# A change to a kernel

A Trainium2 kernel in raw Bass. Each change is traced through the code before it is run; then its result is given, and at the end why.

## The inputs

From the reference program:

~~~python
D_MODEL = 1024
BATCH = 1
SEQ = 512
DEPTH = 2
GRID_W = 64
CTX_LEN = 256
HEAD_DIM = 64
ROPE_BASE = 10000.0
EPS = 1e-6
NEG_INF = -1e30
ATTN_SCALE = HEAD_DIM ** -0.5
Q_BLOCK = 128
CHUNK = 128
A_GROUPS = 4
A_GROUP_DIM = 128
A_WIDTH = A_GROUPS * A_GROUP_DIM
B_HEADS = 4
B_QK_WIDTH = 2 * B_HEADS * HEAD_DIM
B_V_DIM = 2 * HEAD_DIM
B_V_WIDTH = B_HEADS * B_V_DIM
KV_START = 2 * A_WIDTH + B_QK_WIDTH
EVEN_IN = 2 * A_WIDTH + 2 * B_QK_WIDTH + B_V_WIDTH
EVEN_OUT = A_WIDTH + B_V_WIDTH
C_HEADS = 16
C_KV_HEADS = 4
C_GROUP = C_HEADS // C_KV_HEADS
WINDOW = 128
C_Q_WIDTH = C_HEADS * HEAD_DIM
C_KV_WIDTH = C_KV_HEADS * HEAD_DIM
C_IN = C_Q_WIDTH + 2 * C_KV_WIDTH
FFN_HIDDEN = ((8 * D_MODEL + 3 * 256 - 1) // (3 * 256)) * 256
N_EVEN = (DEPTH + 1) // 2
N_ODD = DEPTH // 2
ALPHA = (2 * DEPTH) ** 0.25
BETA = (8 * DEPTH) ** -0.25
LN_EPS = 1e-6
D_FF = ((math.ceil(8 * D_MODEL / 3) + 255) // 256) * 256
RWKV_HEAD = 64
D_A = 3 * D_MODEL // 4
H_A = D_A // RWKV_HEAD
def setup_inputs(seed=0):
    out = dict(first_inputs(seed))
    for name, value in second_inputs(seed + 1).items():
        if name != "x":
            out[name + "_2"] = value
    return out
def setup_inputs(seed=0):
    import zlib
    import numpy as np
    out = dict(_drawn_inputs(seed))
    spreads = {}
    factors = {'norm1_g': 8.0,
     'norm2_g': 6.718,
     'sgu_b': 3.604,
     'diff_lq1': 200.0,
     'diff_lk1': 4.423,
     'diff_lq2': 4.447,
     'diff_subln_g': 8.0,
     'odd_sink': 8.0,
     'final_g': 2.812,
     'ctx_2': 14.806,
     'ada_b_2': 5.44,
     'ev_w2_2': 8.0,
     'ev_a0_2': 8.0,
     'ev_a2_2': 6.339,
     'ev_k_k_2': 170.932,
     'ev_k_a_2': 6.936,
     'ev_r_k_2': 3.054,
     'ev_lnx_g_2': 200.0,
     'ev_lnx_b_2': 200.0,
     'ev_pool_scale_2': 37.187,
     'od_rpb_2': 64.0}
    for name, (base, spread) in spreads.items():
        noise = np.random.default_rng([zlib.crc32(name.encode()), seed]).standard_normal(out[name].shape)
        drawn = base * np.exp(spread * noise) if base else spread * noise
        out[name] = __import__('jax').numpy.asarray(drawn.astype(out[name].dtype))
    for name, factor in factors.items():
        out[name] = (out[name] * factor).astype(out[name].dtype)
    return out
~~~

## The kernel

This version passes the check below. Parts that the changes do not touch are left out, as marked.

~~~python
import math
from contextlib import ExitStack
import concourse.bass as bass
from concourse import mybir
F32 = mybir.dt.float32
F32R = mybir.dt.float32r
ALU = mybir.AluOpType
ACT = mybir.ActivationFunctionType
AX = mybir.AxisListType
P = 128
D = 1024
KC = D // P
LAT, CTX = 512, 256
TOK = LAT + CTX
# ... lines 15 to 75 left out
class Feed:
# ... lines 77 to 83 left out
        for _, n, pattern in plan:
# ... lines 85 to 87 left out
    def count(self, stage, j):
        _, _, pattern = self.plan[stage]
        slot = pattern[j][0]
        before = self.base[stage][slot] + sum(1 for e in pattern[:j] if e[0] == slot)
        return slot, before, sum(1 for e in pattern if e[0] == slot)
    def issue(self, sp, stage, i, ahead=None, only=None):
        for j, (slot, src, mul, off) in enumerate(self.plan[stage][2]):
            if only is not None and j != only:
                continue
            slot, before, per = self.count(stage, j)
# ... lines 98 to 119 left out
    def wait(self, pe, i, j):
        slot, before, per = self.count(self.at, j)
        pe.wait_ge(self.landed[slot], 16 * per * i + 16 * (before + 1))
        return slot
    def done(self, matmul, j):
        matmul.then_inc(self.used[self.count(self.at, j)[0]], 1)
    def wait_done(self, eng, i, j):
        slot, before, per = self.count(self.at, j)
        eng.wait_ge(self.used[slot], per * i + before + 1)
class Split:
    def __init__(self, k, st, slots, width=KC * P):
# ... lines 131 to 138 left out
    def write_high(self, act, i, j, base=0):
        feed = self.k.feed
        slot, before, per = feed.count(feed.at, j)
# ... lines 142 to 145 left out
    def write_low(self, pool, i, j, base=0):
        feed = self.k.feed
        slot, before, per = feed.count(feed.at, j)
# ... lines 149 to 152 left out
    def wait(self, pe, i, j):
        feed = self.k.feed
        slot, before, per = feed.count(feed.at, j)
# ... lines 156 to 159 left out
    def products_of(self, pe, dst, weights, values, first=True, last=True):
# ... lines 161 to 164 left out
class ModulationProducts:
# ... lines 166 to 193 left out
    def turn(self, pe, bank, at, rows, n):
        return pe.matmul(bank[:, bass.ds(at, 2)], rows[:, n * P:(n + 1) * P], self.pick[:, :], start=True, stop=True)
class SideModulation:
    def __init__(self, k, st, names, groups=6 * D // 512, bank=6, at=0):
# ... lines 198 to 201 left out
        self.bank, self.acc = k.ps[:, bank, at:at + 8 * groups], k.ps[:, 7, :]
# ... lines 203 to 234 left out
    def turn(self, pe, group):
# ... lines 236 to 238 left out
        for n in range(4):
            mm = self.products.turn(pe, self.bank, 8 * group + 2 * n, self.rows, n)
        mm.then_inc(self.turned, 1)
    def finish(self, dve, dst, bias):
        dve.wait_ge(self.turned, self.groups)
        both = self.bank.rearrange("p (n s) -> p n s", s=2)
# ... lines 245 to 250 left out
def program(nc, io, out):
# ... lines 252 to 255 left out
    with ExitStack() as ctx:
# ... lines 257 to 262 left out
        k.ones = sb("ones", [P, P])
        k.eps = sb("eps", [P, 2])
        k.ps = ctx.enter_context(nc.psum_tensor("ps", [P, 8, 512], F32))
# ... lines 266 to 283 left out
        with mixer(k, True, TOK, (4, TOK, 4, 512)):
# ... lines 285 to 290 left out
        with channel_mixer(k):
            feed_forward(k, TOK, 5, True, lambda st: rms_stream(k, st, TOK, "ffn", 0), ("c", "cc"), col(k, "ada_b", 48, 48))
        with mixer(k, True, 0, (8, LAT, 2, 256)):
            project_in(k, "window_in", WINDOW_WORK, 6, LAT, rope=True,
                       stream=lambda st: rms_stream(k, st, TOK, "mixer", 1, bank=4))
# ... lines 296 to 299 left out
        with channel_mixer(k):
            feed_forward(k, LAT, 5, True, lambda st: rms_stream(k, st, LAT, "ffn", 1), ("c2", "cc2"), col(k, "ada_b2", 0, 48))
        with mixer(k, True, TOK, lora=True):
# ... lines 303 to 308 left out
        project_out(k, TOK, 2, False, restore=True)
        with channel_mixer(k):
            feed_forward(k, TOK, 5, False, lambda st: layer_stream(k, st, TOK, "ffn", 0), ("c2", "cc2"), col(k, "ada_b2", 48, 48))
        with mixer(k, True, 0, (8, LAT + 64, 8, 1024)):
            project_in(k, "neighbour_in", NEIGHBOUR_WORK, 5, LAT, more=lambda sp: load_column_mask(k, sp),
                       stream=lambda st: layer_stream(k, st, TOK, "mixer", 1, by_columns=True, bank=4, r=3, root_stays=True,
                                                      squares=k.v[:, 0:3, :].rearrange("p t w -> p (t w)").rearrange("p (c t) -> p c t", c=4)))
# ... lines 316 to 323 left out
class mixer:
# ... lines 325 to 344 left out
class channel_mixer(mixer):
# ... lines 346 to 350 left out
def stream_buffers(k, stack, split):
    new = lambda name, dt: stack.enter_context(k.nc.sbuf_tensor(f"{name}{k.stage_no}", [P, KC, TOK], dt))
    k.split = split
    k.hn = (new("hn_high", F32R), new("hn_low", F32R)) if split else new("hn", F32)
def entry_tiles(work):
    return [tile for kind, tiles, *_ in work for tile in tiles]
# ... lines 357 to 386 left out
        out(io["od_out"]), *ffn(io["ffn_g3"], io["ffn_u3"], io["ffn_d3"]),
    ]
def side_plan(io):
    late = ("late", 8, [(s, io["ada0"], 4, 16 + s) for s in range(SIDE)])
    return [late] + [part for w in ("ada1", "ada2", "ada3") for h in range(2) for part in (
        ("first", 1, [(s % SIDE, io[w], 0, 24 * h + s) for s in range(4)]),
        ("up", HALF // 2, [(s % SIDE, io[w], 4, 24 * h + 4 + s) for s in range(4)]))]
def col(k, name, at=0, n=1):
    a = COL[name][0] + at
    return k.small[:, a:a + n]
def region(k, r, n=TOK):
    return k.psf[:, 1024 * r:1024 * r + n]
def load_inputs(k):
    with Stage(k, "load") as st:
        @st.block.sync
        def _(sp):
            for dst, src in ((k.small[:, :], k.io["small"]), (k.h[:, :, :], k.io["h0"])):
                sp.dma_start(dst, src).then_inc(k.setup_sem, 16)
            k.feed.issue(sp, 0, 0, ahead=True)
            sp.wait_ge(k.setup_sem, 32)
        @st.block.vector
        def _(dve):
            dve.memset(k.ones[:, :], 1.0)
            dve.memset(k.eps[:, 0:1], EPS)
            dve.memset(k.eps[:, 1:2], GN_EPS)
def store(k, out):
    with Stage(k, "store") as st:
        @st.block.sync
        def _(sp):
            sp.dma_start(out, k.h[:, :, 0:LAT]).then_inc(k.out_sem, 16)
            sp.wait_ge(k.out_sem, 16)
def modulation(k, c, cc, bias):
    feed = k.feed
    GROUPS = 4
    with ExitStack() as k.tmp, Stage(k, "modulation") as st:
        products = ModulationProducts(k, st, (c, cc))
# ... lines 423 to 429 stand in the diff
        def _(sp):
            products.load(sp)
            feed.program(sp)
        @st.block.gpsimd
        def _(pool):
            st.clear_last(pool)
        @st.block.scalar
        def _(act):
            products.scalar(act)
            act.sem_inc(loaded, KC)
            for c in range(KC):
                sums.scalar(act, c)
            norm.scalar(act)
        @st.block.tensor
        def _(pe):
            def turn(g):
                pe.wait_ge(rows_copied, g + 1)
                for n in range(4):
                    mm = products.turn(pe, outs, 8 * g + 2 * n, rows[:, g % 2, :], n)
                mm.then_inc(turned, 1)
            pe.wait_ge(products.vec_ready, 1)
            for g in range(GROUPS):
                if g >= 2:
                    pe.wait_ge(rows_copied, g - 1)
                for j in range(RING):
                    slot = feed.wait(pe, g, j)
                    for c_ in range(KC):
                        mm = products.product(pe, acc[:, g % 2, j * P:(j + 1) * P], c_, k.ring[:, slot, c_ * P:(c_ + 1) * P])
                    feed.done(mm, j)
                if g == 1:
                    pe.wait_ge(products.pick_ready, 1)
                if g > 0:
                    turn(g - 1)
                if g < 2:
                    for c_ in range(4 * g, 4 * g + 4):
                        sums.tensor(pe, c_)
# ... lines 466 to 480 left out
            both = outs.rearrange("p (n s) -> p n s", s=2)
            for s in range(2):
                dve.tensor_tensor(k.mod[:, 0:4 * GROUPS, s], both[:, :, s], col(k, bias, 0, 4 * GROUPS), ALU.add)
    feed.at += 1
def pad_bias(k, sp, zeros):
    sp.dma_start(k.padded.rearrange("(p r) c -> p r c", p=120),
                 zeros[0:120, 0:PADW].unsqueeze(1).to_broadcast([120, 2, PADW])).then_inc(k.bias_sem, 16)
    sp.wait_ge(k.bias_sem, 16)
    left = GRID_W - 16
    sp.dma_start(k.padded[:, left:left + DCOL], k.io["rpb"]).then_inc(k.bias_sem, 16)
    sp.wait_ge(k.bias_sem, 32)
def place_bias(k, sp, c):
    left = GRID_W - 16
    padded = k.padded.rearrange("(h r) c -> h r c", h=16)
    for half in range(2):
        for r in range(8):
            dst = k.bias_table[:, half, r, c, :, :]
            sp.dma_start(dst, padded[:, 7 - r:15 - r, left + 7 - 8 * half - c:left + 39 - 8 * half - c]).then_inc(k.bias_sem, 16)
def quarter_sums(k, pe, bank, values, q, first, last):
    for i in range(4):
        mm = pe.matmul(k.ps[32 * i:32 * i + 32, bank, 0:q], k.ones[:, 0:32], values[:, q * i:q * (i + 1)], start=first, stop=last)
    return mm
class StreamSums:
    def __init__(self, k, st, tokens, bank, updated, base, squares=None):
        self.k, self.tokens, self.bank, self.updated, self.base, self.sq = k, tokens, bank, updated, base, squares
        self.squared, self.summed = st.sem("stream_squared"), st.sem("stream_summed")
    def scalar(self, act, c):
        act.wait_ge(self.updated, self.base + c + 1)
        if c >= len(self.sq):
            act.wait_ge(self.summed, c - len(self.sq) + 1)
        act.activation(self.sq[c % len(self.sq)], self.k.h[:, c, 0:self.tokens], ACT.Square).then_inc(self.squared, 1)
    def tensor(self, pe, c):
        if self.sq:
            pe.wait_ge(self.squared, c + 1)
            values = self.sq[c % len(self.sq)]
        else:
# ... lines 517 to 522 stand in the diff
        self.pick, self.picks_ready = st.sb("pick", [P, 4, P], F32R), st.sem("picks_ready")
        self.factor = st.sb("factor", [P, self.q])
        self.high, self.low = st.sb("factor_high", [P, self.q], F32R), st.sb("factor_low", [P, self.q], F32R)
    def build(self, act):
        act.activation(self.pick[:, :, :], self.k.ones[:, :].unsqueeze(1).to_broadcast([P, 4, P]), ACT.Copy, scale=0.0)
        act.drain()
        for i in range(4):
            rows = slice(32 * i, 32 * i + 32)
            ins = act.activation(self.pick[rows, i, :], self.k.ones[rows, :], ACT.Copy, scale=1.0 / 32)
        ins.then_inc(self.picks_ready, 1)
    def add(self, pe, bank, values, first, last):
        return quarter_sums(self.k, pe, bank, values, self.q, first, last)
    def total(self, bank):
        return self.k.ps[:, bank, 0:self.q]
    def split(self, dve):
        dve.drain()
        dve.tensor_scalar(self.high[:, :], self.factor[:, :], 1.0, None, ALU.mult)
        dve.drain()
        return dve.tensor_tensor(self.low[:, :], self.factor[:, :], self.high[:, :].bitcast(F32), ALU.subtract)
    def spread(self, pe, dst):
        pe.wait_ge(self.picks_ready, 1)
        for i in range(4):
            edges = [self.q * i] + [e for e in (512,) if self.q * i < e < self.q * (i + 1)] + [self.q * (i + 1)]
            for a, b in zip(edges, edges[1:]):
                cols = slice(a - self.q * i, b - self.q * i)
                pe.matmul(dst[:, a:b], self.pick[:, i, :], self.high[:, cols], start=True, stop=False)
                mm = pe.matmul(dst[:, a:b], self.pick[:, i, :], self.low[:, cols], start=False, stop=True)
        return mm
def by_groups(x):
# ... lines 552 to 559 stand in the diff
        self.sums = None if rooted else TokenSums(k, st, self.normed)
        self.sq = st.sb("norm_sq", [P, 4, TOK]) if squares is None else squares
        self.gains, self.shifts = st.sb("norm_gains", [P, KC, 2]), st.sb("norm_shifts", [P, KC, 2])
        self.bank, self.root = bank, region(k, r, self.normed)
        self.squared, self.summed = st.sem("norm_squared"), st.sem("norm_summed")
        self.var_ready, self.root_ready = st.sem("norm_var_ready"), st.sem("norm_root_ready")
        self.split_ready, self.spread, self.scaled = st.sem("norm_root_split"), st.sem("norm_root_spread"), st.sem("norm_stream_scaled")
        self.high_ready, self.low_ready, self.low_pool = st.sem("norm_stream_high"), st.sem("norm_stream_low"), st.sem("norm_low_pool")
        self.by_pool = () if by_columns else (2, 4, 6)
        if offset is not None:
            self.mean_split, self.mean_spread = st.sem("norm_mean_split"), st.sem("norm_mean_spread")
            self.centred = st.sem("norm_centred")
        if kept:
            self.kept_root = self.root if root_stays else st.sb("kept_root", [P, self.normed])[:, :]
            self.keeps = st.sb("kept", [P, 2, KC])
            self.root_stays, self.keep_done = root_stays, st.sem("norm_stream_kept")
        if context:
            self.landed = st.sem("norm_context_landed")
    def load(self, sp):
        if self.context:
            sp.dma_start(self.k.h[:, :, LAT:TOK], self.k.io["ctx2"]).then_inc(self.landed, 16)
    def wait(self, pe, c):
        if c in self.by_pool:
            pe.wait_ge(self.low_pool, self.by_pool.index(c) + 1)
        else:
            pe.wait_ge(self.low_ready, c + 1 - sum(1 for e in self.by_pool if e < c))
    def after_split(self, pool):
        pool.wait_ge(self.split_ready, 1)
    def gpsimd(self, pool, only=None):
        k, n = self.k, self.tokens
        for c in self.by_pool if only is None else (only,):
            pool.wait_ge(self.high_ready, c + 1)
            pool.tensor_tensor(k.hn[1][:, c, 0:n], self.sq[:, c % 4, 0:n], k.hn[0][:, c, 0:n].bitcast(F32),
                               ALU.subtract).then_inc(self.low_pool, 1)
    def tensor(self, pe):
        n = self.normed
        if self.offset is not None:
            pe.wait_ge(self.mean_split, 1)
            self.sums.spread(pe, self.root).then_inc(self.mean_spread, 1)
# ... lines 599 to 604 stand in the diff
        n = self.normed
        for c in range(KC):
            act.wait_ge(self.centred, c + 1)
            if c >= 4:
                act.wait_ge(self.summed, c - 3)
            act.activation(self.sq[:, c % 4, 0:n], self.k.h[:, c, 0:n], ACT.Square).then_inc(self.squared, 1)
    def scalar(self, act):
        if self.offset is not None:
            self.sums.build(act)
            self.squares(act)
        self.roots(act)
        if self.offset is None:
            self.sums.build(act)
    def roots(self, act):
        act.wait_ge(self.var_ready, 1)
        act.activation(self.sums.factor[:, :], self.sums.factor[:, :], ACT.Sqrt).then_inc(self.root_ready, 1)
    def high(self, act, chunks=range(KC)):
        k = self.k
        for c in chunks:
            act.wait_ge(self.scaled, c + 1)
            if self.by_columns and c >= 2:
                act.wait_ge(self.low_ready, c - 1)
            for a, b, s in spans(self.tokens):
                src = self.sq[:, self.slot(c), a:b]
                dst = self.sq[:, 2 + c % 2, a:b] if self.by_columns else src if c in self.by_pool else k.hn[0][:, c, a:b]
                pieces = [(dst, src)]
                if self.by_columns and a == 0:
                    grid, groups = dst.rearrange("p (j r c) -> p j r c", r=8, c=8), by_groups(src)
                    pieces = [(grid[:, 0, :, :], groups[:, 7, :, :]), (grid[:, 1:8, :, :], groups[:, 0:7, :, :])]
                for to, part in pieces:
                    ins = act.activation(to, part, ACT.Identity, bias=self.shifts[:, c, s:s + 1])
            if self.by_columns or c in self.by_pool:
                act.drain()
                slot = 2 + c % 2 if self.by_columns else c % 4
                ins = act.activation(k.hn[0][:, c, 0:self.tokens], self.sq[:, slot, 0:self.tokens], ACT.Copy)
            ins.then_inc(self.high_ready, 1)
    def slot(self, c):
        return c % 2 if self.by_columns else c % 4
    def low(self, dve, c):
        k = self.k
        dve.wait_ge(self.high_ready, c + 1)
        if self.by_columns:
            n = self.tokens
            dve.tensor_tensor(k.hn[1][:, c, 0:n], self.sq[:, 2 + c % 2, 0:n], k.hn[0][:, c, 0:n].bitcast(F32),
                              ALU.subtract).then_inc(self.low_ready, 1)
            return
        for a, b, s in spans(self.tokens):
            ins = dve.scalar_tensor_tensor(out=k.hn[1][:, c, a:b], in0=self.sq[:, c % 4, a:b], scalar=self.shifts[:, c, s:s + 1],
                                           in1=k.hn[0][:, c, a:b].bitcast(F32), op0=ALU.add, op1=ALU.subtract)
        ins.then_inc(self.low_ready, 1)
    def scale(self, dve, c):
# ... lines 656 to 659 left out
        for a, b, s in spans(self.tokens):
# ... lines 661 to 663 left out
            else:
                ins = dve.scalar_tensor_tensor(out=dst, in0=src, scalar=gain, in1=self.root[:, a:b], op0=ALU.mult, op1=ALU.mult)
        ins.then_inc(self.scaled, 1)
    def centre(self, dve):
        n, sums = self.normed, self.sums
        dve.tensor_scalar(sums.factor[:, :], sums.total(self.bank), -1.0 / D, None, ALU.mult)
        sums.split(dve).then_inc(self.mean_split, 1)
        dve.wait_ge(self.mean_spread, 1)
        for c in range(KC):
            dve.tensor_tensor(self.k.h[:, c, 0:n], self.k.h[:, c, 0:n], self.root, ALU.add).then_inc(self.centred, 1)
    def vector(self, dve, weights=None):
# ... lines 675 to 677 left out
        if self.rooted:
# ... lines 679 to 684 left out
    def factor(self, dve, meanwhile=None):
        sums = self.sums
        dve.tensor_scalar(sums.factor[:, :], sums.total(self.bank), 1.0 / D, EPS, ALU.mult, ALU.add).then_inc(self.var_ready, 1)
# ... lines 688 to 709 left out
            dve.tensor_scalar(self.keeps[:, 0, :], self.gain, ALPHA, None, ALU.mult)
            if self.offset is not None:
                dve.tensor_scalar(self.keeps[:, 1, :], self.offset, ALPHA, None, ALU.mult)
    def apply(self, dve):
        dve.drain()
        if self.context:
            dve.wait_ge(self.landed, 16)
        if not self.rooted:
            dve.wait_ge(self.spread, 1)
        self.scale(dve, 0)
        for c in range(1, KC):
            self.scale(dve, c)
            if c - 1 not in self.by_pool:
                self.low(dve, c - 1)
        self.low(dve, KC - 1)
        if self.kept and not self.root_stays:
            dve.tensor_copy(self.kept_root, self.root)
            dve.drain()
    def keep(self, dve):
        k, n = self.k, self.normed
        for c in range(KC):
            dve.scalar_tensor_tensor(out=k.h[:, c, 0:n], in0=k.h[:, c, 0:n], scalar=self.keeps[:, 0, c:c + 1],
                                     in1=self.kept_root, op0=ALU.mult, op1=ALU.mult)
        dve.drain()
        if self.context:
            ins = dve.tensor_scalar(k.h[:, :, n:TOK], k.h[:, :, n:TOK], ALPHA, None, ALU.mult)
        for c in range(KC if self.offset is not None else 0):
            ins = dve.tensor_scalar(k.h[:, c, 0:n], k.h[:, c, 0:n], self.keeps[:, 1, c:c + 1], None, ALU.add)
        ins.then_inc(self.keep_done, 1)
        dve.drain()
def rms_stream(k, st, tokens, which, layer, **more):
    scale_at, shift_at, gain = (1, 0, "norm1") if which == "mixer" else (4, 3, "norm2")
    return NormedStream(k, st, tokens, scale_at, shift_at, col(k, gain, layer * KC, KC), **more)
def layer_stream(k, st, tokens, which, n, **more):
    scale_at, shift_at = (1, 0) if which == "mixer" else (4, 3)
# ... lines 745 to 750 stand in the diff
                norm.wait(pe, step)
            elif step < KC:
                pe.wait_ge(norm.high_ready, step + 1)
            for n, (e, dst, tokens) in enumerate(tiles):
                c = step - LAG * n
                if not 0 <= c < KC:
                    continue
                if c == 0 and low:
                    split.wait(pe, 0, e)
                elif c == 0:
                    pe.wait_ge(split.high_ready, e + 1)
                slot, cols = e % split.slots, slice(c * P, (c + 1) * P)
                for a, b, _ in spans(tokens):
                    high, values = split.high[:, slot, cols], k.hn[0][:, c, a:b]
                    if low:
                        pe.matmul(dst[:, a:b], split.low[:, slot, cols], values, start=False, stop=False)
                        mm = pe.matmul(dst[:, a:b], high, k.hn[1][:, c, a:b], start=False, stop=c == KC - 1)
                    else:
                        pe.matmul(dst[:, a:b], high, values, start=c == 0, stop=False)
                if c == KC - 1 and low:
                    mm.then_inc(split.products, 1)
def layer_norm(k, tokens, which, bank):
    with ExitStack() as k.tmp, Stage(k, "layernorm") as st:
        sums = TokenSums(k, st, tokens)
        sq = st.sb("sq", [P, 4, TOK])
        mean_split, mean_spread, centred = st.sem("mean_split"), st.sem("mean_spread"), st.sem("centred")
        squared, summed, var_ready, root_ready = st.sem("squared"), st.sem("summed"), st.sem("var_ready"), st.sem("root_ready")
        split_ready, spread, scaled = st.sem("split_ready"), st.sem("spread"), st.sem("scaled")
        mean, rstd = region(k, 1, tokens), region(k, 3, tokens)
        g, b = col(k, "ln_g", which * KC, KC), col(k, "ln_b", which * KC, KC)
        @st.block.gpsimd
        def _(pool):
            st.clear_last(pool)
        @st.block.tensor
        def _(pe):
# ... lines 786 to 806 left out
        def _(dve):
            dve.tensor_scalar(sums.factor[:, :], sums.total(bank), -1.0 / D, None, ALU.mult)
# ... lines 809 to 820 left out
def tile_products(k, pe, i, j, dst, src, tokens, split=None, chunks=range(KC), first=True, last=True, between=None):
    slot = split.wait(pe, i, j) if split else k.feed.wait(pe, i, j)
    for a, b, _ in spans(tokens):
# ... lines 824 to 839 left out
    for a, b, _ in spans(tokens):
# ... lines 841 to 844 left out
    for a, b, _ in spans(tokens):
# ... lines 846 to 864 left out
def project_out(k, tokens, gate_at, squares, restore=False):
    with ExitStack() as k.tmp, Stage(k, "project") as st:
        split, table = Split(k, st, 2), st.sb("table", [P, 1])
        mixed = st.sb("mixed_high", [P, KC, tokens], F32R), st.sb("mixed_low", [P, KC, tokens], F32R)
        high_ready, low_ready = st.sem("mixed_high_ready"), st.sem("mixed_low_ready")
        updated, restored = st.sem("stream_updated"), st.sem("stream_restored")
        sq = st.sb("sq", [P, 2, tokens]) if squares else None
        sums = StreamSums(k, st, tokens, 6, updated, 0, [sq[:, 0, :], sq[:, 1, :]] if squares else None)
        @st.block.sync
        def _(sp):
            if restore:
                sp.dma_start(k.h[:, :, :], k.saved_h).then_inc(restored, 16)
            k.feed.program(sp)
        @st.block.gpsimd
        def _(pool):
            st.clear_last(pool)
            pool.wait_ge(low_ready, KC)
            for n in range(1, KC):
                split.write_low(pool, n // 4, n % 4)
        @st.block.scalar
        def _(act):
            split.write_high(act, 0, 0)
            for c in range(KC):
                act.activation(mixed[0][:, c, :], k.mo[:, c, 0:tokens], ACT.Copy).then_inc(high_ready, 1)
                if c == 3:
                    split.write_high(act, 0, 1)
            act.activation(table[:, :], k.eps[:, 0:1], ACT.Sqrt)
            for n in range(KC):
                if n + 2 < KC:
                    split.write_high(act, (n + 2) // 4, (n + 2) % 4)
                if squares:
                    sums.scalar(act, n)
        @st.block.tensor
        def _(pe):
            def first_tile(c, weights, values):
                for a, b, _ in spans(tokens):
                    mm = pe.matmul(region(k, 0)[:, a:b], weights[:, 0, c * P:(c + 1) * P], values[:, c, a:b],
                                   start=c == 0 and weights is split.high and values is mixed[0],
# ... lines 903 to 908 stand in the diff
                first_tile(c, split.high, mixed[0])
                if c == 1:
                    split.wait(pe, 0, 0)
                if c:
                    first_tile(c - 1, split.low, mixed[0])
            first_tile(KC - 1, split.low, mixed[0])
            for c in range(KC):
                pe.wait_ge(low_ready, c + 1)
                mm = first_tile(c, split.high, mixed[1])
            mm.then_inc(split.products, 1)
            for n in range(1, KC):
                i, j = divmod(n, 4)
                if n >= 3:
                    pe.wait_ge(updated, n - 2)
                tile_products(k, pe, i, j, region(k, n % 3, tokens), mixed, tokens, split)
                sums.tensor(pe, n - 1)
            sums.tensor(pe, KC - 1)
        @st.block.vector
        def _(dve):
            split.write_low(dve, 0, 0)
            for c in range(KC):
                dve.wait_ge(high_ready, c + 1)
                dve.tensor_tensor(mixed[1][:, c, :], k.mo[:, c, 0:tokens], mixed[0][:, c, :].bitcast(F32),
                                  ALU.subtract).then_inc(low_ready, 1)
            if restore:
                dve.wait_ge(restored, 16)
            for n in range(KC):
                split.wait_done(dve, n // 4, n % 4)
                residual(k, dve, tokens, gate_at, n, n % 3).then_inc(updated, 1)
    k.feed.at += 1
    k.mo_stack.close()
def residual(k, dve, tokens, gate_at, n, r):
    for a, b, s in spans(tokens):
        hs = k.h[:, bass.ds(n, 1), a:b].rearrange("p a t -> p (a t)")
        ins = dve.scalar_tensor_tensor(out=hs, in0=region(k, r)[:, a:b], scalar=k.mod[:, bass.ds(n + gate_at * KC, 1), s],
                                       in1=hs, op0=ALU.mult, op1=ALU.add)
    return ins
def feed_forward(k, tokens, gate_at, squares, stream, next_c=None, next_bias=None):
    feed, side = k.feed, k.side
    FIRST, UP, DOWN = 2, 4 * (HALF // 2), 8
    with ExitStack() as k.tmp, Stage(k, "feed") as st:
# ... lines 950 to 955 left out
        gate, whole = st.sb("gate", [P, tokens])[:, :], region(k, 2, tokens)
# ... lines 957 to 961 left out
        sums = StreamSums(k, st, tokens, 4, y_free, 10, [gate] if squares else None)
        GATE, UPR = region(k, 0, tokens), region(k, 1, tokens)
# ... lines 964 to 996 left out
        def _(pe):
            split.start(pe)
            for h in range(2):
                (first, _), (up, _), (down, _) = sections(h)
                def chunk(i, p, n):
                    pe.wait_ge(gated, n + (HALF * h + 1))
                    tile_products(k, pe, i, 2 * p, GATE, k.hn, tokens, split)
                    pe.wait_ge(multiplied, n + (HALF * h + 1))
                    tile_products(k, pe, i, 2 * p + 1, UPR, k.hn, tokens, split)
# ... lines 1006 to 1037 left out
                for n in range(1, DOWN):
                    pe.wait_ge(y_free, 8 * h + n + 1)
                    tile_products(k, pe, n // 4, n % 4, region(k, n % 2, tokens), hid, tokens, split, chunks=range(HALF))
# ... lines 1041 to 1046 left out
        def _(act):
            act.sem_inc(gated, 1)
            for h in range(2):
# ... lines 1050 to 1081 left out
                for n in range(DOWN):
                    if n + 1 < DOWN:
                        split.write_high(act, (n + 1) // 4, (n + 1) % 4, e2)
                    if h and squares:
# ... lines 1086 to 1138 left out
def project_in(k, name, work, slots, q_tokens, rope=False, more=None, stream=None):
    feed = k.feed
    T = TOK // P
    entries, at = [], 0
    for _, tiles, _ in work:
        entries.append(at)
        at += len(tiles)
    features = [n for n, (kind, *_) in enumerate(work) if kind != "v"]
    ranks = {n: f for f, n in enumerate(features)}
    with ExitStack() as k.tmp, Stage(k, name) as st:
        split = Split(k, st, slots)
        norm = stream(st) if stream else None
# ... lines 1151 to 1178 left out
        def _(pe):
# ... lines 1180 to 1188 left out
            if norm:
                norm.tensor(pe)
                early_products(k, pe, norm, split, [(entries[n], region(k, n), place(n)[1]) for n in range(2)])
            tokens_done = 0
            for n, (kind, tiles, _) in enumerate(work):
                if kind == "v":
                    for e in range(len(tiles)):
                        split.wait(pe, 0, entries[n] + e)
                    first = entries[n] % slots
                    for t in range(T):
# ... lines 1199 to 1202 left out
                        mm = wide_token_products(k, pe, k.ps[:, 4 + tokens_done % 2, 0:P * len(tiles)], k.hn, t,
                                                 slice(first, first + len(tiles)), split)
                        if t < T - 1:
                            mm.then_inc(values_done, 1)
                        else:
                            mm.then_inc(split.products, len(tiles))
                        tokens_done += 1
                else:
# ... lines 1211 to 1214 left out
                    if n == 0 and not norm:
                        first_tile_products(k, pe, region(k, f % 2, tokens), k.hn, tokens, split)
                    elif not (norm and n < 2):
                        tile_products(k, pe, 0, entries[n], region(k, f % 2, tokens), k.hn, tokens, split)
# ... lines 1219 to 1223 left out
        def _(act):
# ... lines 1225 to 1235 left out
            for n, (kind, tiles, first) in enumerate(work):
                last = entries[n] + len(tiles) - 1
                if kind == "v":
                    if norm and norm.kept and not groups:
                        act.wait_ge(norm.keep_done, 1)
                    for t in range(T):
# ... lines 1242 to 1245 left out
                        bank = 4 + (groups * T + t) % 2
                        act.activation(k.v[:, t, P * first:P * (first + len(tiles))], k.ps[:, bank, 0:P * len(tiles)],
# ... lines 1248 to 1250 left out
                else:
# ... lines 1252 to 1254 left out
                    src, again = region(k, ranks[n] % 2, tokens), dst.shape[1] - tokens
# ... lines 1256 to 1278 left out
class PairAttention:
# ... lines 1280 to 1299 left out
    def score_area(self, n, s):
        return self.k.ps[:, 2 * s + n % 2, :] if self.narrow else region(self.k, s)
    def turn_area(self, n, s):
        width = P * len(self.steps[n]["blocks"])
        return self.k.ps[:, 4 + s, 0:width] if self.narrow else region(self.k, 2, width)
    def tensor(self, pe):
        k, steps = self.k, self.steps
        before = 2 if self.narrow else 1
# ... lines 1308 to 1329 left out
        def values(n):
# ... lines 1331 to 1334 left out
            tiles = step["values"]
            for b, (tile, rows) in enumerate(tiles):
                for s in range(2):
                    mm = pe.matmul(self.out(step["pair"])[64 * s:64 * s + 64, step["cols"]], tile[rows, 64 * s:64 * s + 64],
                                   self.turned[rows, n % 2, s, b * P:(b + 1) * P], start=b == 0, stop=b == len(tiles) - 1)
# ... lines 1340 to 1401 left out
        dst, src = self.k.mo[:, pair, :], self.out(pair)
# ... lines 1403 to 1405 left out
def gating_mlp(k):
    nc, feed = k.nc, k.feed
    T, G = TOK // P, 4
    with Stage(k, "gating") as st:
        split = Split(k, st, 5)
        norm = rms_stream(k, st, TOK, "mixer", 0, rooted=True, r=3, squares=k.mo[:, 0:4, :])
# ... lines 1412 to 1439 left out
        def _(pe):
            def gates(g):
                if g >= 2:
                    pe.wait_ge(u_ready, g - 1)
                tile_products(k, pe, 0, ENTRY[g], region(k, U_REGION[g]), k.hn, TOK, split)
            def mix(g):
# ... lines 1446 to 1448 left out
                for t in range(T):
                    mm = pe.matmul(region(k, MIX_REGION[g])[:, t * P:(t + 1) * P], v[:, t, g * P:(g + 1) * P], wst[:, g, :],
# ... lines 1451 to 1453 left out
            early_products(k, pe, norm, split, [(ENTRY[0], region(k, U_REGION[0]), TOK)])
            for e in range(1, 5):
                split.wait(pe, 0, e)
            for t in range(T):
                if t >= 4:
                    pe.wait_ge(v_ready, t - 3)
                wide_token_products(k, pe, k.ps[:, t % 4, :], k.hn, t, slice(1, 5), split).then_inc(v_done, 1)
# ... lines 1461 to 1470 left out
        def _(act):
            def gelu_u(g):
                split.wait_done(act, 0, ENTRY[g])
                act.activation(u[:, g, :], region(k, U_REGION[g]), ACT.Gelu).then_inc(u_ready, 1)
# ... lines 1475 to 1494 left out
        def _(dve):
# ... lines 1496 to 1513 left out
            for g in range(G):
# ... lines 1515 to 1517 left out
                dve.tensor_tensor(mo.rearrange("p (t c) -> p t c", t=T), region(k, MIX_REGION[g]).rearrange("p (t c) -> p t c", t=T),
                                  bias.unsqueeze(1).to_broadcast([P, T, P]), ALU.add)
# ... lines 1520 to 1523 left out
def diff_attention(k):
    H, T = 4, TOK // P
    N = H * T
    FIRST = 2 * KC
    with Stage(k, "diff") as st:
# ... lines 1529 to 1542 left out
        squares, scale = st.sb("squares", [P, N]), st.sb("scale", [P, N])
# ... lines 1544 to 1572 left out
        def _(pe):
            def scores(n):
# ... lines 1575 to 1579 left out
                for at, (a, b) in enumerate(u["keys"]):
                    for s in range(2):
                        half = slice(64 * s, 64 * s + 64)
                        mm = pe.matmul(region(k, s)[:, a - u["off"]:b - u["off"]], k.q[half, u["h"], u["t"] * P:(u["t"] + 1) * P],
# ... lines 1584 to 1586 left out
            def turn(n):
# ... lines 1588 to 1590 left out
                for b in range(units[n]["n"] // P):
                    cols = slice(b * P, (b + 1) * P)
                    mm = pe.transpose(region(k, 2)[:, cols], mixed[:, n % 2, cols], ident[:, :])
                mm.then_inc(turn_done, 1)
            def values(n):
# ... lines 1596 to 1599 left out
                tiles = range(u["off"] // P, T)
                for b, tile in enumerate(tiles):
                    mm = pe.matmul(out_area, turned[:, n % 2, b * P:(b + 1) * P],
                                   k.v[:, tile, u["h"] * P:(u["h"] + 1) * P], start=b == 0, stop=b == len(tiles) - 1)
# ... lines 1604 to 1618 left out
            for h in range(H):
# ... lines 1620 to 1622 left out
                for t in range(T):
                    mm = pe.transpose(region(k, h % 2)[:, t * P:(t + 1) * P], o[:, T * h + t, :], ident[:, :])
                mm.then_inc(head_turned, 1)
        @st.block.scalar
        def _(act):
# ... lines 1628 to 1635 left out
            def copy(n):
# ... lines 1637 to 1639 left out
                act.activation(turned[:, n % 2, 0:units[n]["n"]], region(k, 2, units[n]["n"]), ACT.Copy).then_inc(turned_ready, 1)
# ... lines 1641 to 1653 left out
            for h in range(H):
                act.wait_ge(head_turned, h + 1)
                act.activation(k.mo[:, 4 + h, :], region(k, h % 2), ACT.Copy, scale=gain[:, :]).then_inc(head_read, 1)
        @st.block.vector
        def _(dve):
            def maxima(n):
                u = units[n]
                for s in range(2):
# ... lines 1662 to 1664 left out
                    dve.tensor_tensor_reduce(scores_out[:, s, 0:u["n"]], region(k, s, u["n"]), none[:, 0:u["n"]], -1.0, HUGE,
# ... lines 1666 to 1683 left out
            def add_squares(h):
                dve.wait_ge(squared, h + 1)
                dve.tensor_reduce(squares[:, T * h:T * (h + 1)], osq[:, :, :], AX.X, ALU.add).then_inc(squares_read, 1)
# ... lines 1687 to 1719 left out
            dve.scalar_tensor_tensor(out=scale[:, :], in0=squares[:, :], scalar=1.0 / P, in1=scale[:, :],
# ... lines 1721 to 1724 left out
            for h in range(H):
                part = o[:, T * h:T * (h + 1), :]
                dve.tensor_tensor(part, part, scale[:, T * h:T * (h + 1)].unsqueeze(2).to_broadcast([P, T, P]),
                                  ALU.mult).then_inc(scaled, 1)
    side.at += 1
def window_attention(k):
    with Stage(k, "window") as st:
# ... lines 1732 to 1735 left out
        for pair in range(8):
            kc = pair // 4
            for t in range(4):
# ... lines 1739 to 1741 left out
                tiles = ([t - 1] if left else []) + [t, 4, 5]
                n = left + P + CTX
                if t < 3:
                    parts.append((n, n + P, key[:, (t + 1) * P:(t + 2) * P]))
                    tiles.append(t + 1)
                    n += P
                steps.append(dict(n=n, pair=pair, first=t == 0, cols=slice(t * P, (t + 1) * P), parts=parts,
                                  q=k.q[:, pair, t * P:(t + 1) * P], blocks=range(0, n, P),
                                  values=[(k.v[:, tile, P * kc:P * (kc + 1)], slice(0, P)) for tile in tiles],
                                  mask=mask[:, (0 if left else P):(0 if left else P) + n]))
        att = PairAttention(k, st, steps, 640, 1)
        N = len(steps)
# ... lines 1754 to 1804 left out
def neighbourhood_attention(k):
    LEFT = {0: [(128, 256), (64, 128)], 1: [(128, 384)], 2: [(256, 512)], 3: [(384, 512), (0, 64)]}
    AT, WIDTH = (256, 0, 0, 448), (192, 256, 256, 192)
    with Stage(k, "neighbour") as st:
# ... lines 1809 to 1828 left out
        N = len(steps)
# ... lines 1830 to 1839 left out
        def _(pool):
            def mask_bias(pair, s):
# ... lines 1842 to 1846 left out
                def add(at, kind, a, b):
                    dst = out[:, at:at + 64 * (b - a)].rearrange("p (j r c) -> p j r c", r=8, c=8)
                    seen = k.column_mask[:, kind, 8 * a:8 * b].rearrange("p (j c) -> p j c", c=8)
                    return pool.tensor_tensor(dst, raw[:, a:b, :, :], seen.unsqueeze(2).to_broadcast([P, b - a, 8, 8]), ALU.add)
# ... lines 1851 to 1909 left out
def lora_and_pooling(k):
    feed = k.feed
    wide_high, wide_low, _ = k.lora
    with Stage(k, "lora") as st:
# ... lines 1914 to 1917 left out
        with ExitStack() as front:
            rest, k.tmp = k.tmp, front
            norm = NormedStream(k, st, TOK, 1, 0, col(k, "final", 0, KC), kept=True, context=True,
                                root_stays=True, bank=4, r=3)
# ... lines 1922 to 1951 left out
        def _(pe):
            split.start(pe)
            norm.tensor(pe)
            early_products(k, pe, norm, split, [(0, region(k, 0), TOK), (1, region(k, 1), TOK)])
            tile_products(k, pe, 0, 2, region(k, 2), k.hn, TOK, split)
            pe.wait_ge(norm.keep_done, 1)
            tile_products(k, pe, 0, 3, region(k, 3), k.hn, TOK, split)
# ... lines 1959 to 1961 left out
            for j in range(2):
                for h in range(2):
                    for a, b, _ in spans(TOK):
                        mm = pe.matmul(region(k, 1 + j)[64 * h:64 * h + 64, a:b], poolw[64 * h:64 * h + 64, j, :],
                                       pooled[64 * h:64 * h + 64, j, a:b], start=True, stop=True)
            mm.then_inc(products, 1)
            tile_products(k, pe, 0, 4, region(k, 0), k.hn, TOK, split)
        @st.block.scalar
        def _(act):
# ... lines 1971 to 1975 left out
            for at, j in enumerate(LORA_ORDER):
                if at == 4:
# ... lines 1978 to 1983 left out
                    for n in range(2):
                        act.activation(k.mo[:, 6 + n, :], region(k, 1 + n), ACT.Identity, scale=col(k, "pool_scale", n))
# ... lines 1986 to 1988 left out
                for a, n, off in (((0, LAT, 1), (LAT, CTX, LAT + 2)) if j < 3 else seqs):
                    dst = raw[:, j, off:off + n] if j < 3 else pads[0][:, j - 3, off:off + n]
                    ins = act.activation(dst, region(k, at % 4)[:, a:a + n], ACT.Copy)
# ... lines 1992 to 2028 left out
QT = TOK // 4
class HeadSums:
# ... lines 2031 to 2045 left out
    def quarters(self, pe, bank, values):
        for q in range(4):
            mm = pe.matmul(self.k.ps[32 * q:32 * q + 32, bank, 0:QT], self.bones[:, 48:80], values[:, QT * q:QT * (q + 1)],
                           start=True, stop=True)
        return mm
    def spread(self, pe, bank, factors):
        for q in range(4):
            mm = pe.matmul(self.k.ps[:, bank + q // 2, QT * (q % 2):QT * (q % 2 + 1)], self.pick[:, q, :], factors[:, :],
                           start=True, stop=True)
        return mm
    def spread_area(self, bank):
        return self.k.ps[:, bank:bank + 2, 0:2 * QT]
def by_halves(x):
    return x.rearrange("p (b n) -> p b n", b=2)
def rwkv_in(k):
# ... lines 2061 to 2063 left out
    with Stage(k, "rwkv_in") as st:
# ... lines 2065 to 2068 left out
        sq, root = st.sb("sq", [P, TOK]), st.sb("root", [P, QT])
# ... lines 2070 to 2073 left out
        rooted, inverted, spread, unit_ready = st.sem("rooted"), st.sem("inverted"), st.sem("spread"), st.sem("unit_ready")
# ... lines 2075 to 2105 left out
        def _(pe):
            def spread_root(i):
                pe.wait_ge(inverted, i + 1)
                sums.spread(pe, 6, root).then_inc(spread, 1)
# ... lines 2110 to 2117 left out
            for i in range(PAIRS):
                for m in range(3):
# ... lines 2120 to 2122 left out
                    if t == 0:
                        first_tile_products(k, pe, region(k, 0), k.hn, TOK, split)
                    elif t == 3 * PAIRS - 1:
                        tile_products(k, pe, 0, t, region(k, t % 3), k.hn, TOK, split, between=lambda: add_squares(PAIRS - 1))
                    else:
                        tile_products(k, pe, 0, t, region(k, t % 3), k.hn, TOK, split)
# ... lines 2129 to 2134 left out
        def _(act):
            def take_root(i):
# ... lines 2137 to 2139 left out
                act.activation(root[:, :], k.ps[:, 6, 0:QT], ACT.Sqrt).then_inc(rooted, 1)
# ... lines 2141 to 2144 left out
            for i in range(PAIRS):
                for m in range(3):
# ... lines 2147 to 2154 left out
                    act.activation(raw[:, m, 1:LAT + 1], region(k, t % 3)[:, 0:LAT], ACT.Copy)
                    act.activation(raw[:, m, LAT + 2:TOK + 2], region(k, t % 3)[:, LAT:TOK], ACT.Copy).then_inc(copied, 1)
# ... lines 2157 to 2168 left out
        def _(dve):
# ... lines 2170 to 2180 left out
            def invert(i):
                dve.wait_ge(rooted, i + 1)
                dve.tensor_scalar(root[:, :], root[:, :], 1e-12, 16.0, ALU.max, ALU.mult)
                dve.drain()
                dve.reciprocal(root[:, :], root[:, :]).then_inc(inverted, 1)
# ... lines 2186 to 2207 left out
def rwkv_pairs(k):
# ... lines 2209 to 2217 left out
    with Stage(k, "rwkv") as st:
# ... lines 2219 to 2230 left out
        spare = k.ring[:, :, :].rearrange("p s w -> p (s w)")
        rec, key, unit, a = (spare[:, TOK * n:TOK * (n + 1)] for n in range(4))
        PADDED = NCH * (RC + 1)
        grow_row, fade_row, decay_row = (spare[:, 4 * TOK + PADDED * n:4 * TOK + PADDED * (n + 1)] for n in range(3))
# ... lines 2235 to 2245 left out
        t1, root = st.sb("t1", [P, TOK]), st.sb("root", [P, QT])
# ... lines 2247 to 2255 left out
        R2, R3 = region(k, 2), region(k, 3)
# ... lines 2257 to 2299 left out
        def _(pool):
# ... lines 2301 to 2305 left out
            def level_mask(i, l, c):
# ... lines 2307 to 2309 left out
                return pool.tensor_tensor(ct[:, d, gs, :], lt[d][:, gs, 0, :],
                                          levels[:, d, l, :].unsqueeze(1).to_broadcast([P, GR, RC]), ALU.mult)
# ... lines 2312 to 2345 left out
            def recur(i):
                j = i + 1
                if j < PAIRS:
                    for c in range(2):
# ... lines 2350 to 2355 left out
                        pool.tensor_tensor(xd[:, d, gs, :], ident2[:, :].unsqueeze(1).to_broadcast([P, GR, RC]), ct[:, d, gs, :],
# ... lines 2357 to 2370 left out
        def _(pe):
# ... lines 2372 to 2430 left out
            def spread_root(e):
                pe.wait_ge(S["rec_ready"], e + 1)
                pe.wait_ge(S["bonus_ready"], e + 1)
                for q in range(4):
                    mm = pe.matmul(k.ps[:, 4 + q // 2, QT * (q % 2):QT * (q % 2 + 1)], sums.pick[:, q, :], root[:, :], start=True, stop=True)
# ... lines 2436 to 2597 left out
        def _(act):
# ... lines 2599 to 2652 left out
            def root_y(e):
                act.wait_ge(S["var_done"], e + 1)
                act.activation(root[:, :], k.ps[:, 4, 0:QT], ACT.Sqrt, scale=256.0 / HEAD, bias=eps[:, 0:1]).then_inc(S["root_ready"], 1)
# ... lines 2656 to 2741 left out
        def _(dve):
# ... lines 2743 to 2746 left out
            def centre(j, d):
                dve.drain()
                middle = fade[:, :, RC // 2]
                dve.tensor_tensor(grow[:, :, :], fade[:, :, :], middle.unsqueeze(2).to_broadcast([P, NCH, RC + 1]),
# ... lines 2751 to 2779 left out
            def first_level(i, c):
                d, gs = COMBOS[c]
                dve.tensor_tensor(x[:, d, gs, :], lt[d][:, gs, 0, :], levels[:, d, 0, :].unsqueeze(1).to_broadcast([P, GR, RC]), ALU.mult)
                dve.drain()
                dve.tensor_tensor(xd[:, d, gs, :], ident2[:, :].unsqueeze(1).to_broadcast([P, GR, RC]), x[:, d, gs, :], ALU.subtract)
# ... lines 2785 to 2804 left out
            def invert_root(e):
                dve.wait_ge(S["root_ready"], e + 1)
                dve.reciprocal(root[:, :], root[:, :]).then_inc(S["rec_ready"], 1)
# ... lines 2808 to 2876 left out
            def triangles(j, w):
                u, d = divmod(w, 2)
                dve.wait_ge(S["l_done"], 12 * j + w + 1)
                dve.tensor_tensor(lt[d][:, 2 * u:2 * u + 2, :, :].rearrange("p n j c -> p (n j c)").rearrange("p (m w) -> p m w", m=4),
                                  k.ps[:, triangle_bank(j, w), :].rearrange("p (m w) -> p m w", m=4),
                                  lmask[:, d, :].unsqueeze(1).to_broadcast([P, 4, 2 * RC]), ALU.mult).then_inc(S["lt_ready"], 1)
# ... lines 2883 to 3016 left out
~~~

## The check

Each version is built for the chip and then run in the instruction-level simulator with its race detector on. The run must end, and the outputs must be finite and agree with the reference within bounds. A version can fail by a data race, a semaphore race, a deadlock, NaN or inf, wrong values, a read of memory that it has not written, or a refusal by the build. The simulator fills memory that was never written with NaN and refuses most reads of bytes that still belong to an earlier tile. The race detector takes semaphore waits and drains, with what follows from them, as order. Queue order serves between TensorE's matmuls and transposes, except in the row-tile case below; on another engine it does not order a compute instruction's write after an earlier compute instruction's read, whatever the distance. It also counts as data races, when nothing orders them, two engines on one PSUM bank and 32-partition quadrant, reads included; two matmuls from different row tiles of one tiling mode into one bank and quadrant; and two Pool instructions in which different Q7 cores both read or both write the same 16 partitions, the cores being counted from each operand's start partition. A wait on an engine's compute instruction covers its earlier compute instructions. Most reads of SBUF or PSUM bytes last written under another tensor's name are refused, padding included.

## Change 1, to the kernel above

~~~diff
--- before.py
+++ after.py
@@ -423,7 +423,7 @@
         rows = st.sb("rows", [P, 2, 512])
         rows_copied, turned, group_read = st.sem("rows_copied"), st.sem("turned"), st.sem("group_read")
         acc, outs = k.ps[:, 0:2, :], k.ps[:, 2, 0:8 * GROUPS]
-        norm = rms_stream(k, st, TOK, "mixer", 0, bank=5, r=3)
+        norm = rms_stream(k, st, TOK, "mixer", 0, bank=5, r=3, occupied=False)
         loaded = st.sem("stream_loaded")
         sums = StreamSums(k, st, TOK, 5, loaded, 0, [norm.sq[:, c, :] for c in range(4)])
         @st.block.sync
@@ -517,6 +517,10 @@
             pe.wait_ge(self.updated, self.base + c + 1)
             values = self.k.h[:, c, 0:self.tokens]
         quarter_sums(self.k, pe, self.bank, values, self.tokens // 4, c == 0, c == KC - 1).then_inc(self.summed, 1)
+def occupy(k, pe, dst, count):
+    ones = k.ones[:, :].bitcast(F32R)
+    for _ in range(count):
+        pe.matmul(dst[:, 0:512], ones, ones.unsqueeze(1).to_broadcast([P, 4, P]), start=True, stop=True)
 class TokenSums:
     def __init__(self, k, st, tokens):
         self.k, self.n, self.q = k, tokens, tokens // 4
@@ -552,8 +556,8 @@
     return x.rearrange("p (r j c) -> p j r c", r=8, c=8)
 class NormedStream:
     def __init__(self, k, st, tokens, scale_at, shift_at, gain, offset=None, kept=False, context=False, by_columns=False,
-                 squares=None, root_stays=False, rooted=False, bank=6, r=2):
-        self.rooted = rooted
+                 squares=None, root_stays=False, rooted=False, bank=6, r=2, occupied=True):
+        self.rooted, self.occupied, self.spare = rooted, occupied, 2 * r + 1
         self.k, self.tokens, self.normed = k, tokens, LAT if context else tokens
         self.scale_at, self.shift_at, self.gain, self.offset = scale_at, shift_at, gain, offset
         self.kept, self.context, self.by_columns = kept, context, by_columns
@@ -599,6 +603,8 @@
             for c in range(KC):
                 pe.wait_ge(self.squared, c + 1)
                 self.sums.add(pe, self.bank, self.sq[:, c % 4, 0:n], c == 0, c == KC - 1).then_inc(self.summed, 1)
+        if self.occupied:
+            occupy(self.k, pe, self.k.ps[:, self.spare, :], 12)
         pe.wait_ge(self.split_ready, 1)
         self.sums.spread(pe, self.root).then_inc(self.spread, 1)
     def squares(self, act):
@@ -745,6 +751,8 @@
     return NormedStream(k, st, tokens, scale_at, shift_at, col(k, "ln_g", n * KC, KC), col(k, "ln_b", n * KC, KC), kept=True, **more)
 def early_products(k, pe, norm, split, tiles):
     LAG = 2
+    if norm.occupied:
+        occupy(k, pe, tiles[0][1], 8)
     for step in range(KC + LAG * (len(tiles) - 1)):
         for low in range(2):
             if step < KC and low:
@@ -903,6 +911,7 @@
                                    stop=c == KC - 1 and values is mixed[1])
                 return mm
             split.start(pe)
+            occupy(k, pe, region(k, 0), 12)
             pe.wait_ge(split.high_ready, 1)
             for c in range(KC):
                 pe.wait_ge(high_ready, c + 1)
~~~

### Trace

1. Hunks in diff order.
 - `modulation` passes `occupied=False` to its norm (bank=5, r=3).
 - `occupy` is new: `count` matmuls into `dst[:, 0:512]`, both operands `k.ones` bitcast to F32R, `start=True, stop=True`.
 - `NormedStream.__init__` gains `occupied` (default True) and `spare = 2 * r + 1`.
 - `NormedStream.tensor` issues 12 dummy matmuls into PSUM bank `spare` before the wait on `split_ready`.
 - `early_products` issues 8 dummies into `tiles[0][1]` before its first wait.
 - `project_out` issues 12 dummies into `region(k, 0)` after `split.start(pe)`.
 - No semaphore, SBUF tile or pool is added.

2. Are the operands of `occupy` written? `k.ones` is `sb("ones", [P, P])`; `load_inputs` runs `dve.memset(k.ones[:, :], 1.0)` over all 128 columns, in a stage before every caller. `quarter_sums` already reads it on TensorE. The bitcast keeps the tensor's name. Each output is a finite 128. Never-written bytes are excluded.

3. Are the shapes legal? The stationary operand is [128,128]. The moving one is [128,4,128] with a zero step in the middle dim, 512 columns. The output is [128,512] fp32, 2048 bytes per partition. The Trainium skill's PSUM page limits one matmul output to one bank of 512 fp32, so each destination must start on a bank. `k.ps[:, spare, :]` does. `region(k, 0)` starts at psf column 0, and `GATE` is `region(k, 0, tokens)` with tokens 768 or 512, so `[:, 0:512]` is exactly bank 0. `region(k, U_REGION[0])` starts at 1024·r, also a bank start. Size and partitions hold.

4. Is F32R over a buffer written as F32 legal? The other visible F32R operands (`pick`, `factor_high`, `hn_high`, `mixed_high`) are tiles declared F32R and written through that dtype; `k.ones` is the only visible one memset as F32 and merely bitcast. A builder check that F32R operands come from a rounding producer might refuse this. The Trainium skill does not say that such a check exists; it says that a DMA into a float32r destination counts as a cast. Numerically 1.0 is exact and the result is discarded. This stays open as a builder risk, not a shown fault.

5. Which bank is `spare` in each caller of `tensor` that leaves `occupied` at True?
 - `feed_forward`, rms or layer stream: r=2, bank=6, spare 5.
 - `window_in`: r=2, bank=4, spare 5.
 - `neighbour_in`: r=3, bank=4, spare 7.
 - lora: r=3, bank=4, spare 7; `normed` = LAT = 512, so root is bank 6 alone.
 - `gating_mlp`: `rooted=True`, so `sums` is None; whether it calls `tensor` lies in left-out lines, but `self.sums.spread` would fail on None in the passing code.

 The statistics in `self.bank` (6 or 4) must survive until `dve.tensor_scalar(sums.factor, sums.total(self.bank), ...)`. Spare is never equal to `bank`, so neither the values nor a DVE read of that bank meet the dummies.

6. Can DVE still be reading bank `spare` when the dummies start? That matters for streams with an offset, where the mean sits in `root`. Take `neighbour_in` with root banks 6 and 7. PE spreads the mean and increments `mean_spread`; DVE runs `centre`, reading `self.root` eight times, each `.then_inc(self.centred, 1)`. ACT's `squares` waits `centred >= c + 1` and increments `squared`. PE's loop waits `squared >= c + 1`. First trip c=0 needs 1, middle c=4 needs 5, last c=7 needs 8. `squared` = 8 implies `centred` = 8, thus all eight DVE reads have ended. The dummies follow that loop on PE. Ordered by `pe.wait_ge(self.squared, c + 1)`.

7. Without an offset, PE reaches the dummies with no wait inside `tensor`. Does another engine hold bank 5 or 7 then? In the printed lines of `feed_forward`, bank 5 belongs to `region(k, 2)`, whose first use is this very root spread; DVE reads it in `scale` only after `dve.wait_ge(self.spread, 1)`, which comes after the dummies on PE. In lora, bank 7 belongs to region 3, next written by `tile_products(k, pe, 0, 3, region(k, 3), ...)` after `keep_done`. In `window_in`, bank 5 is next written by the root spread and after that by token products, both issued later on PE. `SideModulation` defaults to banks 6 and 7; `side_plan` gives its parts to one "late" stage, which `side.at += 1` places in `diff_attention`, and to "first"/"up" sections of the feed stages, where spare is 5. Any bank passed explicitly to the side object is in left-out lines. Readers from earlier stages depend on the stage boundary, whose code is left out too; `load_inputs` relies on it for `k.ones` itself.

8. Do the dummies spoil the root? `spread` later writes each column range first with `start=True`. For 768 tokens and q=192, i=2 splits at 512: columns 512–576 go to bank 2r+1 with start, then low adds. For i=3, 576–768 starts again; this clears bits over the bank, while the finished data of 512–576 stays. Every root column is overwritten by a start matmul, so no 128 leaks. For 512 tokens the spare bank holds no root at all. TensorE writes land in issue order by the PSUM page, and all matmuls here use 128 rows, so there is no row-tile conflict. Values hold.

9. `early_products`: dummies go into `tiles[0][1]`, with no wait before them. In `project_in` that is `region(k, 0)`, bank 0; the norm uses banks 4–7, and ACT reads region 0 only after the entry's products. In lora it is also `region(k, 0)`. In gating it is `region(k, U_REGION[0])` while DVE reads the root in region 3; could U_REGION[0] be 3? The real products there start after only `norm.high_ready >= 1`, while DVE still scales chunks 2 to 7 from root, so the passing code already excludes region 3. The first real product is `start=c == 0` with low=0, step 0, which overwrites all 512 columns in bank 0 and any tail in the next bank. At c=7, `stop=c == KC - 1` ends a group holding only real sums. Tile n=1 lies in another region.

10. `project_out`: dummies fill bank 0. `first_tile(0, split.high, mixed[0])` has `start=c == 0 and weights is split.high and values is mixed[0]`, true for both spans, so bank 0 is overwritten. The only in-stage readers of region 0 are `residual(..., n % 3)` at n=0, 3, 6; DVE first does `split.wait_done`, fed by `mm.then_inc(split.products, 1)` after the whole first tile. `StreamSums` uses bank 6. The ACT work that feeds `split.high_ready` does not wait for the dummies, so nothing is delayed into a cycle.

11. Semaphores: dummies increment nothing and wait for nothing. `summed`, `spread`, `products` keep their counts. No deadlock or semaphore race can come from them. `norm.occupied` exists for every `NormedStream`, the rooted one included, and `spare` is set before any use.

12. Weighing: the riskiest access is the unguarded write of bank 2r+1 in `tensor` for layer streams, closed by `pe.wait_ge(self.squared, c + 1)`. For accumulators, `start=True` on each first real matmul closes the leak. What remains is the unrounded F32R bitcast of `k.ones`, on which a builder check could act, and side-modulation placement in left-out lines. The forecast is a pass, with a build refusal as the main alternative.

Verdict before the run: it passes the check (chance of passing: 64 in 100).

### Result

The version passed the check.

## Why change 1 passed

A near version read memory that it had not written, or went out of bounds:

~~~text
RuntimeError: Attempt to read data for sbuf tensor hn_high2 (id: 29) accessed memory that's uninitialized
~~~

From that version to this one:

~~~diff
--- before.py
+++ after.py
@@ -519,6 +519,7 @@
         quarter_sums(self.k, pe, self.bank, values, self.tokens // 4, c == 0, c == KC - 1).then_inc(self.summed, 1)
 def occupy(k, pe, dst, count):
+    ones = k.ones[:, :].bitcast(F32R)
     for _ in range(count):
-        pe.matmul(dst[:, 0:512], k.hn[0][:, 0, 0:P], k.hn[0][:, 1, 0:512], start=True, stop=True)
+        pe.matmul(dst[:, 0:512], ones, ones.unsqueeze(1).to_broadcast([P, 4, P]), start=True, stop=True)
 class TokenSums:
     def __init__(self, k, st, tokens):
@@ -557,5 +558,5 @@
     def __init__(self, k, st, tokens, scale_at, shift_at, gain, offset=None, kept=False, context=False, by_columns=False,
                  squares=None, root_stays=False, rooted=False, bank=6, r=2, occupied=True):
-        self.rooted, self.occupied = rooted, occupied
+        self.rooted, self.occupied, self.spare = rooted, occupied, 2 * r + 1
         self.k, self.tokens, self.normed = k, tokens, LAT if context else tokens
         self.scale_at, self.shift_at, self.gain, self.offset = scale_at, shift_at, gain, offset
@@ -604,5 +605,5 @@
                 self.sums.add(pe, self.bank, self.sq[:, c % 4, 0:n], c == 0, c == KC - 1).then_inc(self.summed, 1)
         if self.occupied:
-            occupy(self.k, pe, self.root, 12)
+            occupy(self.k, pe, self.k.ps[:, self.spare, :], 12)
         pe.wait_ge(self.split_ready, 1)
         self.sums.spread(pe, self.root).then_inc(self.spread, 1)
~~~

The weak place is what the dummy matmuls read, because `occupy` waits for nothing. Here both operands are `ones = k.ones[:, :].bitcast(F32R)`. `load_inputs` fills all 128 columns with `dve.memset(k.ones[:, :], 1.0)`, and the bitcast keeps that tensor's name.

The near version multiplied `k.hn[0][:, 0, 0:P]` by `k.hn[0][:, 1, 0:512]`. `stream_buffers` only allocates `hn_high`. ACT fills it in `high`, after `scaled`, and then raises `high_ready`. Both norm call sites put the dummies ahead of that: before `pe.wait_ge(self.split_ready, 1)` in `tensor`, and before the first `pe.wait_ge(norm.high_ready, step + 1)` in `early_products`. Hence the message on `hn_high2`. Which of the calls met it first is not named; likely the first norm stream that owns that buffer.

The rule, that most reads of unwritten memory are refused, a plain matmul's operands among them, comes from the check and the message.

The destinations hold as well. The bank `2 * r + 1` is never the statistics bank, and the first real matmul of every accumulator in the printed lines has `start=True`, so no 128 reaches a result there. The move from `self.root` to the spare bank is not what the message concerns; its separate effect is not run.

On a chip. No chip run of this version is shown, and a pass in the simulator leaves that open.

The trace in hindsight. Step 2 decided it: it traced the operand to the memset of `k.ones`, the line whose near counterpart failed.

One false detail, in step 9: "start after only `norm.high_ready >= 1`". The first product of a tile also waits for `pe.wait_ge(split.high_ready, e + 1)`. The exclusion of region 3 still stands, since neither wait orders DVE's later `scale` reads.

Step 4's doubt is settled for this case: the builder accepted the bitcast of `k.ones`, filled by `dve.memset`, as an F32R operand. Step 7's doubt about a side bank raised no race.

Steps 2, 7, 9 and 10 rested partly on left-out lines: the call order, the stage boundary, the side object's bank and ACT's waits on region 0.

To carry over. When dummy matmuls are put ahead of a stage's waits to keep TensorE busy, find who wrote each operand before that point, and check that the first real matmul into the same bank has `start=True`.
